# A change to a kernel

A Trainium2 kernel in Tile for eight cores. Each change is traced through the code before it is run; then its result is given, and at the end why.

## The inputs

From the reference program:

~~~python
D_MODEL = 1024
BATCH = 1
SEQ = 256
DEPTH = 2
GRID_W = 64
CTX_LEN = 256
CHUNK = 128
A_GROUP_DIM = 128
A_GROUPS = D_MODEL // A_GROUP_DIM
D_A = A_GROUPS * A_GROUP_DIM
R_HEADS = 4
R_QK_DIM = D_MODEL // 8
R_V_DIM = D_MODEL // 4
D_RQK = R_HEADS * R_QK_DIM
D_RV = R_HEADS * R_V_DIM
D_IN = 2 * D_A + 2 * D_RQK + 2 * D_RV + 2 * D_MODEL
KV_START = 2 * D_A + D_RQK
KV_END = KV_START + D_RQK + D_RV
ROPE_BASE = 10000.0
MOE_GROUPS = 4
EXPERTS_PER_GROUP = 8
N_EXPERTS = MOE_GROUPS * EXPERTS_PER_GROUP
TOP_K = 2
EXPERT_FF = D_MODEL // 2
MOE_BLOCK = 128
EPS = 1e-6
kernel_name = 'hybrid_sgu_retention_hmoe_dit'
_drawn_inputs = setup_float32
def setup_float32(seed: int = 0) -> dict:
    key = jax.random.key(0)
    ks = jax.random.split(key, 24)
    f32 = jnp.float32
    d = D_MODEL
    def nrm(k, shape, s):
        return jax.random.normal(k, shape, f32) * s
    base_logit = jnp.log(2.0 ** (5.0 + jnp.arange(R_HEADS, dtype=f32)) - 1.0)
    return {
        'x': nrm(ks[0], (BATCH, SEQ, d), 1.0),
        'c': nrm(ks[1], (BATCH, d), 1.0),
        'ctx': nrm(ks[2], (BATCH, CTX_LEN, d), 1.0),
        'c_ctx': nrm(ks[3], (d,), 1.0),
        'w_ada': nrm(ks[4], (DEPTH, d, 6 * d), 0.5 * d ** -0.5),
        'b_ada': nrm(ks[5], (DEPTH, 6 * d), 0.02),
        'g_mix': 1.0 + nrm(ks[6], (DEPTH, d), 0.02),
        'g_ffn': 1.0 + nrm(ks[7], (DEPTH, d), 0.02),
        'w_in': nrm(ks[8], (DEPTH, d, D_IN), d ** -0.5),
        'w_s': nrm(ks[9], (DEPTH, A_GROUPS, CHUNK, CHUNK), CHUNK ** -0.5),
        'b_s': 1.0 + nrm(ks[10], (DEPTH, A_GROUPS, CHUNK), 0.02),
        'g_sgu': 1.0 + nrm(ks[11], (DEPTH, D_A), 0.02),
        'decay_logit': base_logit + nrm(ks[12], (DEPTH, 2, R_HEADS), 0.1),
        'w_pa': nrm(ks[13], (DEPTH, D_A, d), D_A ** -0.5),
        'w_pb': nrm(ks[14], (DEPTH, D_RV, d), D_RV ** -0.5),
        'w_out': nrm(ks[15], (DEPTH, d, d), d ** -0.5),
        'w_group': nrm(ks[16], (DEPTH, d, MOE_GROUPS), d ** -0.5),
        'b_group': nrm(ks[17], (DEPTH, MOE_GROUPS), 0.01),
        'w_erouter': nrm(ks[18], (DEPTH, d, N_EXPERTS), d ** -0.5),
        'b_erouter': nrm(ks[19], (DEPTH, N_EXPERTS), 0.01),
        'w1': nrm(ks[20], (DEPTH, N_EXPERTS, d, EXPERT_FF), d ** -0.5),
        'w3': nrm(ks[21], (DEPTH, N_EXPERTS, d, EXPERT_FF), d ** -0.5),
        'w2': nrm(ks[22], (DEPTH, N_EXPERTS, EXPERT_FF, d), EXPERT_FF ** -0.5),
        'g_final': 1.0 + nrm(ks[23], (d,), 0.02),
    }
def setup_float32(seed=0):
    import zlib
    import numpy as np
    out = dict(_drawn_inputs(seed))
    spreads = {}
    factors = {'g_mix': 4.774,
     'g_ffn': 3.173,
     'b_s': 5.356,
     'g_sgu': 8.0,
     'b_group': 8.0,
     'b_erouter': 6.847,
     'g_final': 2.905}
    for name, (base, spread) in spreads.items():
        noise = np.random.default_rng([zlib.crc32(name.encode()), seed]).standard_normal(out[name].shape)
        drawn = base * np.exp(spread * noise) if base else spread * noise
        out[name] = jnp.asarray(drawn.astype(out[name].dtype))
    for name, factor in factors.items():
        out[name] = (out[name] * factor).astype(out[name].dtype)
    return out
def setup_inputs():
    return {k: jnp.asarray(v).astype(jnp.bfloat16) for k, v in setup_float32(0).items()}
~~~

## The kernel

This version passes the check below. Parts that the changes do not touch are left out, as marked.

~~~python
import numpy as np
from concourse import mybir
import concourse.bass as bass
from concourse.kernels.custom_comms import mesh
F32 = mybir.dt.float32
F16 = mybir.dt.float16
BF = mybir.dt.bfloat16
I32 = mybir.dt.int32
AF = mybir.ActivationFunctionType
OP = mybir.AluOpType
AX = mybir.AxisListType
E = mybir.EngineType
# ... lines 13 to 15 left out
CAP = 64
EPS = 1e-6
# ... lines 18 to 26 left out
def _tables():
# ... lines 28 to 30 left out
    rot = np.stack([np.repeat(np.cos(ang), 2, 1).T, np.repeat(np.sin(ang), 2, 1).T], 1).astype(np.float32)
# ... lines 32 to 47 left out
    return dict(rot=rot.astype(np.float16), ex=ex.astype(np.float16), c16=c16, eye=eye)
# ... lines 49 to 51 left out
def _kernel(tc, ins, outs):
    nc = tc.nc
    V, S, P, T = nc.vector, nc.scalar, nc.gpsimd, nc.tensor
    pid = nc.partition_id()
    hv = pid // 2
    jv = pid % 2
    tabs = {k: nc.inline_tensor(v, name="tab_" + k) for k, v in _tables().items()}
    wq = []
    def after(i, first):
        tc.add_manual_dep(i.ins, first.ins.name, mybir.DependencyInfo(mybir.DependencyClass.Sync, mybir.DependencyReason.DATA), reason="order")
# ... lines 62 to 77 left out
    def gather8(dst, src, pat="R p f -> S p R f", aux=False):
        mesh.tile_mesh_allgather_device(tc, dst, src, pat, replica_groups=G8, stream=stream(aux))
    cp = tc.sbuf_pool(name="consts", bufs=1)
# ... lines 81 to 83 left out
    xp = tc.sbuf_pool(name="xch", bufs=3)
    pp = tc.psum_pool(name="ps", bufs=8)
    with cp as cp, wp as wp, ep as ep, ap_ as ac, xp as xp, pp as pp:
        def psum(dt=F32):
            return pp.tile([128, 512 if dt == F32 else 1024], dt, name="ps" if dt == F32 else "psh", tag="ps")
# ... lines 89 to 91 left out
        def rsqrt_act(a):
            S.activation(a, a, AF.Sqrt, scale=1.0 / 1024, bias=epst[:, 0:1])
            V.reciprocal(a, a)
        def warm(src, k):
            pw = psum()
            w = src.shape[-1]
            for i in range(k):
                T.matmul(pw[:, :w], lhsT=src[:, 0:128], rhs=src, start=True, stop=True)
        rows = lambda ap: ap.rearrange("(a p) -> a p", p=128)
        vecA = cp.tile([16, 128], BF, name="vecA")
        S.dma_start(out=vecA[0:8, :], in_=rows(ins["c"][0]))
        S.dma_start(out=vecA[8:16, :], in_=rows(ins["c_ctx"][:]))
        dlb = cp.tile([128, 4], BF, name="dlb")
        S.dma_start(out=dlb[:], in_=ins["decay_logit"][:].rearrange("l d o -> (l d o)").partition_broadcast(128))
        wad0 = ac.tile([128, 8, 256], BF, name="wad0", tag="t4b")
        adv = ins["w_ada"].rearrange("l (k p) c -> l p k c", p=128)
        xin = xp.tile([128, 2, 2, 1024], BF, name="xin", tag="x8")
        for j in range(2):
            nc.sync.dma_start(out=xin[:, 0, j, :], in_=ins["x"][0, j * 128:j * 128 + 128, :])
        for i in range(2):
            nc.sync.dma_start(out=wad0[:, 4 * i:4 * i + 4, :], in_=adv[0][:, 4 * i:4 * i + 4, bass.ds(pid * 256, 256)])
        for j in range(2):
            nc.sync.dma_start(out=xin[:, 1, j, :], in_=ins["ctx"][0, j * 128:j * 128 + 128, :])
        NB = 14
# ... lines 116 to 124 stand in the diff
        ident, swp, tri, ones16 = (c16[:, i, :] for i in range(4))
        vecC = cp.tile([7, 128], BF, name="vecC")
        def load_win(l, names, behind=None):
            win = ins["w_in"][l].rearrange("(k p) c -> p k c", p=128)
            w = {}
            for nm in names:
                if nm in ("w_pa", "w_pb", "w_out"):
                    width, src = 128, ins[nm][l].rearrange("(k p) c -> p k c", p=128)
                else:
                    off, width, idx = {"u": (0, 256, hv), "va": (1024, 256, hv), "q": (2048, 128, hv), "k": (2560, 128, hv), "v": (3072, 256, hv),
                                       "gr": (4096, 256, hv), "ga": (5120, 128, pid), "gb": (6144, 128, pid)}[nm]
                    src = win[:, :, bass.ds(idx * width + off, width)]
                t = wp.tile([128, 8, width], BF, name="w_" + nm, tag="w_" + nm)
                for q in range(2):
                    wdma(t[:, 4 * q:4 * q + 4, :], src[:, 4 * q:4 * q + 4, :], behind=behind)
                w[nm] = t
            return w
        def load_expert(l, e, with_w2=True):
            w1 = ep.tile([128, 8, 512], BF, name="w1", tag="w1", bufs=4)
            w3 = ep.tile([128, 8, 512], BF, name="w3", tag="w3", bufs=4)
            for t, nm in ((w1, "w1"), (w3, "w3")):
                src = ins[nm][l, e].rearrange("(k p) c -> p k c", p=128)
# ... lines 147 to 159 left out
        rot = cp.tile([128, 2, 256], F16, name="rot")
        rotq = cp.tile([128, 2, 128], F16, name="rotq")
# ... lines 162 to 165 left out
        wts = load_win(0, NAMES1[:2])
# ... lines 167 to 180 left out
        ones32 = cp.tile([128, 128], F32, name="ones32")
# ... lines 182 to 184 left out
        mhalf = cp.tile([128, 4], F32, name="mhalf")
# ... lines 186 to 190 left out
        identb = cp.tile([128, 128], BF, name="identb")
# ... lines 192 to 201 left out
        def square(ty):
            S.activation(junk[0][:], xin[:, ty, 0], AF.Square, accum_out=xs[:, ty, 0:1])
            V.tensor_tensor_reduce(out=junk[1][:], in0=xin[:, ty, 1], in1=xin[:, ty, 1], scale=1.0, scalar=0.0, op0=OP.mult, op1=OP.add, accum_out=xs[:, ty, 1:2])
# ... lines 205 to 210 left out
        def transp(ty):
            for kh in range(2):
                px = psum(F16)
                for k in range(4):
                    for j in range(2):
                        T.transpose(px[:, (2 * k + j) * 128:(2 * k + j + 1) * 128], xn[:, ty, j, (4 * kh + k) * 128:(4 * kh + k + 1) * 128], ident)
                pxs.append(px)
        marks = []
        def modulate(ty):
            for k in (0, 4, 1, 5, 2, 6, 3, 7):
                src = pxs[2 * ty + k // 4][:, k % 4 * 256:k % 4 * 256 + 256]
                if k >= 4:
                    S.activation(hT[:, ty, k, :], src, AF.Identity, scale=A1f[:, k, ty:ty + 1], bias=shf[:, k, ty:ty + 1])
                else:
                    i = V.tensor_scalar(out=hT[:, ty, k, :], in0=src, scalar1=A1f[:, k, ty:ty + 1], scalar2=shf[:, k, ty:ty + 1], op0=OP.mult, op1=OP.add)
                    marks.append(i)
# ... lines 227 to 233 stand in the diff
        S.activation(th[:], vA[:], AF.Tanh, scale=0.5)
        V.tensor_scalar(out=th[:], in0=th[:], scalar1=0.5, scalar2=0.5, op0=OP.mult, op1=OP.add)
        V.tensor_tensor(out=cs[:].rearrange("p a b -> p (a b)"), in0=th[:], in1=vA[:], op=OP.mult)
        pm = psum()
        for i in range(2):
            for k in range(8):
                T.matmul(pm[:, 2 * i:2 * i + 2], lhsT=wad0[:, k, i * 128:(i + 1) * 128], rhs=cs[:, :, k], start=(k == 0), stop=(k == 7))
        dec = cp.tile([128, 2, 4, 128], F16, name="dec")
        dl = cp.tile([128, 4], F32, name="dl")
        t4 = cp.tile([128, 4], F32, name="t4")
        V.scalar_tensor_tensor(out=t4[:], in0=dlb[:], scalar=-1.0, in1=dlb[:], op0=OP.mult, op1=OP.min)
        V.tensor_scalar(out=dl[:], in0=dlb[:], scalar1=0.0, scalar2=None, op0=OP.min)
        S.activation(t4[:], t4[:], AF.Exp)
        square(0)
        rstd(0)
        mine0 = cp.tile([128, 4], F32, name="mine0a")
        V.tensor_copy(mine0[:], pm[:, 0:4])
        mf = cp.tile([128, 8, 4], F32, name="mods0a")
        gather8(mf[:], mine0[:])
        square(1)
# ... lines 254 to 266 stand in the diff
        bc8 = lambda o: vd[:, o:o + 8].unsqueeze(2).to_broadcast([128, 8, 2])
        V.tensor_tensor(out=A1f[:], in0=mfv[:, 1], in1=bc8(8), op=OP.add)
        V.scalar_tensor_tensor(out=A1f[:], in0=A1f[:], scalar=1.0, in1=bc8(16), op0=OP.add, op1=OP.mult)
        V.tensor_tensor(out=shf[:], in0=mfv[:, 0], in1=bc8(0), op=OP.add)
        norm(1)
        V.tensor_sub(dl[:], dl[:], t4[:])
        transp(1)
# ... lines 274 to 276 left out
        pxx = psum(BF)
        xobs = []
        def own_block():
            xob = ac.tile([128, 2, 2, 128], BF, name="xob", tag="mT")
            V.tensor_copy(xob[:].rearrange("p t j k -> p (t j) k"), xin[:].rearrange("p t j d -> p (t j) d")[:, :, bass.ds(pid * 128, 128)])
            return xob
        def own_x(xob):
            for t in range(4):
                T.transpose(pxx[:, t * 128:(t + 1) * 128], xob[:, t // 2, t % 2, :], identb[:])
            V.tensor_copy(xT[:].rearrange("p t j k -> p (t j k)"), pxx[:, :512])
        dtmp = {}
        def decay_a(l):
            ta = ac.tile([128, 4, 2, 128], F32, name="ta", tag="t4b")
# ... lines 290 to 310 left out
        def adaln(l, tiles):
# ... lines 312 to 318 left out
            mods = cp.tile([128, 8, 12], F32, name=f"mods{l}")
# ... lines 320 to 322 left out
        def own_mods(l, full, s0):
            o = own[l]
            V.tensor_tensor(out=o[:, s0:6], in0=full[:, :, bass.ds(pid, 1), :].rearrange("p s o c -> p (s o) c"),
                            in1=vc[:, 6 * l + s0:6 * l + 6].unsqueeze(2).to_broadcast([128, 6 - s0, 2]), op=OP.add)
            if s0 == 0:
                V.tensor_scalar(out=A1[:], in0=o[:, 1], scalar1=1.0, scalar2=vc[:, 12 + l:13 + l], op0=OP.add, op1=OP.mult)
        def prep_a(l):
# ... lines 330 to 340 left out
            for ty in range(nt):
# ... lines 342 to 345 left out
                T.matmul(pcb[:, 128 + ty * 128:256 + ty * 128], lhsT=ones32[:], rhs=dg[:], start=True, stop=True)
# ... lines 347 to 349 left out
            gather8(cba[:, :nt * 36], cbs[:, :nt * 36], "R p f -> S (R p) f", aux=True)
            V.tensor_copy(B2b[:, :nt], pcb[:, 128:128 + nt * 128].rearrange("p (t e) -> p t e", t=nt))
            lay[l].update(A2=A2, gt1h=gt1h, wrA=wrA, B2b=B2b, cba=cba)
        def prep_b(l):
# ... lines 354 to 356 left out
            T.matmul(pcs[:, :nt * 36], lhsT=ones32[0:8, :], rhs=lay[l]["cba"][:, :nt * 36], start=True, stop=True)
            for lo, n, src in ((0, 4, slice(0, 4)), (4, 8, bass.ds(hv * 8 + 4, 8))):
                V.tensor_tensor(out=cB[:, :nt, lo:lo + n], in0=pcs[:, :nt * 36].rearrange("p (t e) -> p t e", t=nt)[:, :, src], in1=brb[:, l, src].unsqueeze(1).to_broadcast([128, nt, n]), op=OP.add)
            lay[l]["cB"] = cB
        def layer(l, hT, wts, experts, hook):
            nt = 2 if l == 0 else 1
            n = nt * 128
            M = 2 * n
            NT = 2 * nt
            h_tile = lambda k, j, ty: hT[:, ty, k, j * 128:j * 128 + 128]
            h_all = lambda k: hT[:, :nt, k, :].rearrange("p t (j m) -> p j t m", j=2)
            def x8(nm):
# ... lines 369 to 456 stand in the diff
                for i, (a, t) in enumerate(src):
                    T.matmul(po[:, ty * 256:ty * 256 + 256], lhsT=sc[:, a, :], rhs=v16[:, t, :], start=(i == 0), stop=(i == len(src) - 1))
# ... lines 459 to 481 stand in the diff
                for b in range(2):
# ... lines 483 to 494 stand in the diff
                                       scalar=vc[:, 16 + 2 * l + b:17 + 2 * l + b], in1=bsb[:, 2 * l + b, :].unsqueeze(1).to_broadcast([128, nt, 128]), op0=OP.mult, op1=OP.add)
            ya = ac.tile([128, 512], F16, name="ya", tag="ya")
# ... lines 497 to 503 stand in the diff
                    T.transpose(pot[:, b * n + ty * 128:b * n + ty * 128 + 128], on[:, ty, b * 128:(b + 1) * 128], ident)
            yb = ac.tile([128, 512], F16, name="yb", tag="yb")
            V.scalar_tensor_tensor(out=yb[:, :M], in0=gr[:, :M], scalar=0.5, in1=pot[:, :M], op0=OP.mult, op1=OP.mult)
            ybA = x8("ybA")
            gather8(ybA, yb[:, :M])
# ... lines 509 to 517 stand in the diff
                p_ = psum()
                for k in range(8):
                    T.matmul(p_[:, :M].rearrange("p (j m) -> p j m", j=2), lhsT=wts[nm][:, k, :], rhs=yA[:, k - k % 2:k - k % 2 + 2, (k % 2) * n:(k % 2) * n + n], start=(k == 0), stop=(k == 7))
                V.scalar_tensor_tensor(out=tm[:, ab, :M], in0=sg[:, ab, :M], scalar=1.0, in1=p_[:, :M], op0=OP.add, op1=OP.mult)
            mT = ac.tile([128, 512], F16, name="mT", tag="mT")
            V.tensor_tensor(out=mT[:, :M], in0=tm[:, 0, :M], in1=tm[:, 1, :M], op=OP.add)
            mA = x8("mA")
            gather8(mA, mT[:, :M])
            hook("merged")
            warm(mT[:, :M], 4 * (2 // nt))
# ... lines 528 to 530 left out
            for k in range(8):
                T.matmul(pout[:, :M], lhsT=wts["w_out"][:, k, :], rhs=mA[:, k, :], start=(k == 0), stop=(k == 7))
            for ty in range(nt):
                V.scalar_tensor_tensor(out=xT[:, ty], in0=pout[:, :M].rearrange("p (j t k) -> p j t k", j=2, t=nt)[:, :, ty, :], scalar=d["gt1h"][:, ty:ty + 1], in1=xT[:, ty], op0=OP.mult, op1=OP.add)
            sq = ac.tile([128, 2, 2, 128], BF, name="sq", tag="t2a")
            S.activation(sq[:, :nt], xT[:, :nt], AF.Square)
# ... lines 537 to 552 left out
            tiny = ac.tile([128, 1], F32, name="tiny", tag="tiny")
# ... lines 554 to 613 left out
            pgs = small("pgs", NT)
# ... lines 615 to 634 left out
            for hh in range(4):
                pg_ = psum()
# ... lines 637 to 647 left out
            def up(e, xe=None):
# ... lines 649 to 656 left out
                ta = ac.tile([128, 256], F32, name="ea", tag="ea", bufs=2)
                S.activation(ta[:], p1[:, 0:256], AF.Tanh, scale=0.5)
                V.scalar_tensor_tensor(out=ta[:], in0=ta[:], scalar=1.0, in1=p1[:, 0:256], op0=OP.add, op1=OP.mult)
                at = ac.tile([128, 4, CAP], F16, name="at", tag="at", bufs=2)
# ... lines 661 to 671 left out
            for pr in range(2):
                pc = psum(F16)
# ... lines 674 to 685 left out
            for db in range(8):
                pc = psum()
# ... lines 688 to 690 left out
            def further(e, pmo):
# ... lines 692 to 695 left out
                pg_ = psum()
# ... lines 697 to 702 left out
                pc = psum(F16)
                for t in range(NT):
                    T.transpose(pc[0:CAP, t * 128:(t + 1) * 128], oo[:, t], ident)
                S.copy(cw[0:CAP, 0, :M], pc[0:CAP, :M])
                for hf in range(2):
# ... lines 708 to 710 left out
                    (S.copy if hf == 0 else V.tensor_copy)(y16[0:CAP, 0, hf * 512:(hf + 1) * 512], py[0:CAP, :])
                for db in range(8):
                    pc = psum()
                    T.matmul(pc[:, :M], lhsT=y16[0:CAP, 0, db * 128:(db + 1) * 128], rhs=cw[0:CAP, 0, :M], start=True, stop=True)
                    V.tensor_tensor(out=as_[:, db, :], in0=as_[:, db, :], in1=pc[:, :M], op=OP.add)
# ... lines 716 to 718 left out
                    with tc.If(cnt[e] > CAP):
                        V.tensor_copy(pmo[:], pm_[:, :, e])
                        further(e, pmo)
                        with tc.If(cnt[e] > 2 * CAP):
                            with tc.For_i(0, (cnt[e] - (CAP + 1)) // CAP):
                                further(e, pmo)
# ... lines 725 to 734 stand in the diff
            sq = ac.tile([128, 2, 2, 128], BF, name="sq", tag="t2a")
            S.activation(sq[:, :nt], xT[:, :nt], AF.Square)
            tiny = ac.tile([128, 1], F32, name="tiny", tag="tiny")
            S.activation(tiny[:], ones32[:, 0:1], AF.Sqrt)
            pr = psum()
            for t in range(2 * nt):
                T.matmul(pr[:, t:t + 1], lhsT=sq[:, t % nt, t // nt, :], rhs=onesb[:], start=True, stop=True)
            col = ac.tile([128, 4], F32, name="sscol", tag="sscol")
            V.tensor_copy(col[:, :2 * nt], pr[:, :2 * nt])
            call = ac.tile([128, 8, 4], F32, name="ssall", tag="ssall")
            gather8(call[:, :, :2 * nt], col[:, :2 * nt])
            mid()
            rs = ac.tile([128, 4], F32, name="ssr", tag="ssr")
            V.tensor_reduce(out=rs[:, :2 * nt], in_=call[:, :, :2 * nt].rearrange("p r f -> p f r"), axis=AX.X, op=OP.add)
# ... lines 749 to 755 stand in the diff
                wts.update(load_win(0, NAMES1[4:]))
                for q in range(4):
                    wdma(adr0[:, 2 * q:2 * q + 2, :], adv[0][:, 2 * q:2 * q + 2, bass.ds(pid * 512 + 2048, 512)])
                wts.update(load_win(0, NAMES2))
                pre0.extend([load_expert(0, 0), load_expert(0, 1)])
            elif at == "rotary":
                V.tensor_copy(rotq[:], rot[:, :, bass.ds(jv * 128, 128)])
                decay_b(0)
                xobs.append(own_block())
            elif at == "consts":
                late_constants()
            elif at == "proj":
                own_x(xobs[0])
                mods[0] = adaln(0, [adr0[:, k] for k in range(8)])
                decay_a(1)
                decay_b(1)
            elif at == "merged":
                own_mods(0, mods[0], 2)
                prep_a(0)
            elif at == "stats":
                prep_b(0)
                pre0.extend([load_expert(0, 2), load_expert(0, 3)])
            elif at == "expert" and x == 0:
                for nm, ks, width in (("ga", (0,), 1024), ("gb", (1,), 1024), ("w_pa", (2,), 1024), ("w_pb", (3,), 1024), ("w_out", (4,), 1024), ("gr", (5, 6), 2048), ("u", (7,), 2048)):
                    t = wp.tile([128, width], BF, name="adr1", tag="w_" + nm)
                    for i, k in enumerate(ks):
                        wdma(t[:, i * 768:(i + 1) * 768], adv[1][:, k, bass.ds(pid * 768, 768)])
                        adr1.append(t[:, i * 768:(i + 1) * 768])
                wts1.update(load_win(1, NAMES1[:4]))
            elif at == "combined":
                mods[1] = adaln(1, adr1)
                pace[0] = 3
                wts1.update(load_win(1, NAMES1[4:] + NAMES2))
                pace[0] = 3
# ... lines 790 to 851 stand in the diff
            V.tensor_scalar(out=of[:], in0=xT[:, 0], scalar1=vc[:, 20:21], scalar2=None, op0=OP.mult)
            for j in range(2):
                T.transpose(pf[:, j * 128:(j + 1) * 128], of[:, j], eye32[:])
        rsf = ss_cols(1, out_tokens)
        ob = ac.tile([128, 2, 128], BF, name="ob", tag="hs")
        for j in range(2):
            V.tensor_scalar(out=ob[:, j], in0=pf[:, j * 128:(j + 1) * 128], scalar1=rsf[:, j:j + 1], scalar2=None, op0=OP.mult)
        oall = xp.tile([128, 2, 1024], BF, name="oall", tag="x8")
        gather8(oall[:], ob[:], "R p j c -> S p j (R c)")
        for j in range(2):
            (nc.sync if j == 0 else S).dma_start(out=outs[0][0, j * 128:(j + 1) * 128, :], in_=oall[:, j, :])
~~~

## The check

Each version is built for the chip and then run in the instruction-level simulator with its race detector on. The run must end, and the outputs must be finite and agree with the reference within bounds. A version can fail by a data race, a semaphore race, a deadlock, NaN or inf, wrong values, a read of memory that it has not written, or a refusal by the build. The simulator fills memory that was never written with NaN and refuses most reads of bytes that still belong to an earlier tile. Tile gives a tile its slot at its first write; tiles of one tag take their slots in the order in which the code first writes them, while other ready work may be reordered; a deadlock over slots is found when the kernel is built.

## Change 1, to the kernel above

~~~diff
--- before.py
+++ after.py
@@ -116,9 +116,10 @@
         vecB = cp.tile([NB, 128], BF, name="vecB")
         c16 = cp.tile([128, 4, 128], F16, name="c16")
         P.dma_start(out=c16[:], in_=tabs["c16"][:])
-        vecD = cp.tile([24, 128], BF, name="vecD")
+        vecD = cp.tile([32, 128], BF, name="vecD")
         P.dma_start(out=vecD[0:16, :], in_=rows(ins["b_ada"][0, 0:2048]))
         P.dma_start(out=vecD[16:24, :], in_=rows(ins["g_mix"][0]))
+        P.dma_start(out=vecD[24:32, :], in_=rows(ins["b_ada"][1, 0:1024]))
         for l in range(2):
             P.dma_start(out=vecB[6 * l:6 * l + 6, :], in_=ins["b_ada"][l].rearrange("(s d p) -> s d p", d=8, p=128)[:, bass.ds(pid, 1), :].rearrange("s o p -> (s o) p"))
         P.dma_start(out=vecB[12:14, :], in_=ins["g_mix"][:, bass.ds(pid * 128, 128)])
@@ -227,7 +228,7 @@
         own = [cp.tile([128, 6, 2], F32, name=f"own{l}") for l in range(2)]
         A1 = cp.tile([128, 2], F32, name="A1")
         vc = cp.tile([128, 24], F32, name="vc")
-        vd = cp.tile([128, 24], F32, name="vd")
+        vd = cp.tile([128, 32], F32, name="vd")
         xn = xp.tile([128, 2, 2, 1024], F16, name="xn", tag="x8")
         hT = xp.tile([128, 2, 8, 256], F16, name="hT", tag="x8")
         pxs = []
@@ -254,13 +255,13 @@
         S.activation(t4[:], t4[:], AF.Ln, bias=1.0)
         S.activation(tiny0[:], ones32[:, 0:1], AF.Tanh)
         pvb = psum(BF)
-        T.transpose(pvb[:, 0:24], vecD[:], identb[:24, :24])
-        T.transpose(pvb[:, 24:24 + NB], vecB[:], identb[:NB, :NB])
+        T.transpose(pvb[:, 0:32], vecD[:], identb[:32, :32])
+        T.transpose(pvb[:, 32:32 + NB], vecB[:], identb[:NB, :NB])
         norm(0)
         rstd(1)
         transp(0)
-        V.tensor_copy(vd[:], pvb[:, 0:24])
-        V.tensor_copy(vc[:, 0:NB], pvb[:, 24:24 + NB])
+        V.tensor_copy(vd[:], pvb[:, 0:32])
+        V.tensor_copy(vc[:, 0:NB], pvb[:, 32:32 + NB])
         mfv = mf[:].rearrange("p r f -> p (r f)").rearrange("p (s d c) -> p s d c", s=2, c=2)
         shf = cp.tile([128, 8, 2], F32, name="shf")
         A1f = cp.tile([128, 8, 2], F32, name="A1f")
@@ -369,88 +370,177 @@
                 t = xp.tile([128, 8, 512], F16, name=nm, tag="x8")
                 return t[:].rearrange("p r f -> p (r f)")[:, :8 * M].rearrange("p (r f) -> p r f", r=8)
             kT = ac.tile([128, 2, 2, 128], F16, name="kT", tag="kT")
-            def keys(ty):
-                pk = psum()
-                for k in range(8):
-                    T.matmul(pk[:, :256], lhsT=wts["k"][:, k, :], rhs=hT[:, ty, k, :], start=(k == 0), stop=(k == 7))
-                (V.tensor_copy if ty == 0 else S.copy)(kT[:, :, ty, :], pk[:, :256].rearrange("p (j m) -> p j m", j=2))
-            ho = ac.tile([128, 2, 8, 128], F16, name="ho", tag="t4a")
-            def own_tokens(ty):
-                V.tensor_copy(ho[:, ty], hT[:, ty].rearrange("p k (j m) -> p k j m", j=2)[:, :, bass.ds(jv, 1), :].rearrange("p k o m -> p k (o m)"))
-            hook("start")
-            keys(0)
-            own_tokens(0)
-            if l == 0:
-                keys(1)
-                own_tokens(1)
             qT = ac.tile([128, 256], F16, name="qT", tag="qT")
-            pq = psum()
-            for k in range(8):
-                T.matmul(pq[:, :n], lhsT=wts["q"][:, k, :], rhs=ho[:, :nt, k, :], start=(k == 0), stop=(k == 7))
-            V.tensor_copy(qT[:, :n], pq[:, :n])
             rt = ac.tile([128, 384], F32, name="rt", tag="t2a")
             rt2 = ac.tile([128, 384], F32, name="rt2", tag="t2b")
-            hook("rotary")
-            V.tensor_tensor(out=rt2[:, 0:256].rearrange("p (a b) -> p a b", a=2), in0=kT[:, :, 0, :], in1=rot[:, 0, :].rearrange("p (a b) -> p a b", a=2), op=OP.mult)
-            V.tensor_tensor(out=rt2[:, 256:384], in0=qT[:, 0:128], in1=rotq[:, 0, :], op=OP.mult)
             vg = ac.tile([128, 2, 256], F32, name="vg", tag="t2c")
             st = ac.tile([128, 2, 2], F32, name="st", tag="st")
-            pva = psum()
-            for ty in range(nt):
-                for k in range(8):
-                    T.matmul(pva[:, ty * 256:ty * 256 + 256], lhsT=ho[:, ty, k, :], rhs=wts["va"][:, k, :], start=(k == 0), stop=(k == 7))
-            for ty in range(nt):
-                S.activation(vg[:, ty], pva[:, ty * 256:ty * 256 + 256], AF.Gelu_apprx_tanh, accum_out=st[:, ty, 0:1])
             sqv = ac.tile([128, 256], F32, name="sqv", tag="sqv")
-            for ty in range(nt):
-                S.activation(sqv[:], vg[:, ty], AF.Square, accum_out=st[:, ty, 1:2])
             sta = ac.tile([128, 8, 4], F32, name="sta", tag="sta")
-            gather8(sta[:, :, :2 * nt], st[:, :nt].rearrange("p a b -> p (a b)"))
-            psw = psum()
-            T.matmul(psw[:, 0:256], lhsT=swp, rhs=kT[:, :, 0, :], start=True, stop=True)
-            T.matmul(psw[:, 256:384], lhsT=swp, rhs=qT[:, 0:128], start=True, stop=True)
-            V.tensor_tensor(out=rt[:, 0:256], in0=psw[:, 0:256], in1=rot[:, 1, :], op=OP.mult)
-            V.tensor_tensor(out=rt[:, 256:384], in0=psw[:, 256:384], in1=rotq[:, 1, :], op=OP.mult)
-            V.tensor_tensor(out=kT[:, :, 0, :], in0=rt[:, 0:256].rearrange("p (a b) -> p a b", a=2), in1=rt2[:, 0:256].rearrange("p (a b) -> p a b", a=2), op=OP.add)
-            V.tensor_tensor(out=qT[:, 0:128], in0=rt[:, 256:384], in1=rt2[:, 256:384], op=OP.add)
+            uT = ac.tile([128, 512], F16, name="uT", tag="uT")
+            v16 = ac.tile([128, 4, 256], F16, name="v16", tag="t2d")
+            sc = ac.tile([128, 6, 128], F16, name="sc", tag="sc")
+            mu = ac.tile([128, 2, 2], F32, name="mu", tag="mu")
+            m2 = ac.tile([128, 2], F32, name="m2", tag="m2")
+            vn = ac.tile([128, 2, 256], F16, name="vn", tag="vn")
+            ho = ac.tile([128, 2, 8, 128], F16, name="ho", tag="t4a") if l == 0 else None
+            def gelu_stats(pva):
+                for ty in range(nt):
+                    S.activation(vg[:, ty], pva[:, ty * 256:ty * 256 + 256], AF.Gelu_apprx_tanh, accum_out=st[:, ty, 0:1])
+                for ty in range(nt):
+                    S.activation(sqv[:], vg[:, ty], AF.Square, accum_out=st[:, ty, 1:2])
+                gather8(sta[:, :, :2 * nt], st[:, :nt].rearrange("p a b -> p (a b)"))
+            def rotary_a():
+                V.tensor_tensor(out=rt2[:, 0:256].rearrange("p (a b) -> p a b", a=2), in0=kT[:, :, 0, :], in1=rot[:, 0, :].rearrange("p (a b) -> p a b", a=2), op=OP.mult)
+                V.tensor_tensor(out=rt2[:, 256:384], in0=qT[:, 0:128], in1=rotq[:, 0, :], op=OP.mult)
+            def rotary_b():
+                psw = psum()
+                T.matmul(psw[:, 0:256], lhsT=swp, rhs=kT[:, :, 0, :], start=True, stop=True)
+                T.matmul(psw[:, 256:384], lhsT=swp, rhs=qT[:, 0:128], start=True, stop=True)
+                V.tensor_tensor(out=rt[:, 0:256], in0=psw[:, 0:256], in1=rot[:, 1, :], op=OP.mult)
+                V.tensor_tensor(out=rt[:, 256:384], in0=psw[:, 256:384], in1=rotq[:, 1, :], op=OP.mult)
+                V.tensor_tensor(out=kT[:, :, 0, :], in0=rt[:, 0:256].rearrange("p (a b) -> p a b", a=2), in1=rt2[:, 0:256].rearrange("p (a b) -> p a b", a=2), op=OP.add)
+                V.tensor_tensor(out=qT[:, 0:128], in0=rt[:, 256:384], in1=rt2[:, 256:384], op=OP.add)
+            def scores():
+                psc = psum()
+                for t in range(4):
+                    T.matmul(psc[:, t * 128:(t + 1) * 128], lhsT=kT[:, t // 2, t % 2, :], rhs=qT[:, 0:128], start=True, stop=True)
+                V.tensor_tensor(out=sc[:, 0:4, :].rearrange("p a b -> p (a b)"), in0=psc[:, :512], in1=dec[:, l].rearrange("p a b -> p (a b)"), op=OP.mult)
+            def va_stats():
+                V.tensor_reduce(out=mu[:, :nt], in_=sta[:, :, :2 * nt].rearrange("p (h j) (t s) -> p j t s h", j=2, s=2)[:, bass.ds(jv, 1)].rearrange("p o t s h -> p (o t) s h"), axis=AX.X, op=OP.add)
+                V.tensor_scalar(out=mu[:, :nt], in0=mu[:, :nt], scalar1=1.0 / 1024, scalar2=None, op0=OP.mult)
+                V.tensor_tensor(out=m2[:, :nt], in0=mu[:, :nt, 0], in1=mu[:, :nt, 0], op=OP.mult)
+                V.tensor_tensor(out=mu[:, :nt, 1], in0=mu[:, :nt, 1], in1=m2[:, :nt], op=OP.subtract)
+                V.tensor_scalar(out=mu[:, :nt, 1], in0=mu[:, :nt, 1], scalar1=0.0, scalar2=EPS, op0=OP.max, op1=OP.add)
+                P.tensor_tensor(out=mu[:, :nt, 1], in0=mu[:, :nt, 1], in1=mhalf[:, :nt], op=OP.pow)
+            def gate_a():
+                for ty in range(nt):
+                    V.tensor_scalar(out=vn[:, ty], in0=vg[:, ty], scalar1=mu[:, ty, 0:1], scalar2=mu[:, ty, 1:2], op0=OP.subtract, op1=OP.mult)
             def projT(nm):
                 p_ = psum()
                 for b in range(2):
                     for k in range(8):
                         T.matmul(p_[:, b * n:(b + 1) * n], lhsT=wts[nm][:, k, b * 128:(b + 1) * 128], rhs=ho[:, :nt, k, :], start=(k == 0), stop=(k == 7))
                 return p_[:, :M]
-            uT = ac.tile([128, 512], F16, name="uT", tag="uT")
-            if l == 1:
-                keys(1)
-                S.activation(uT[:, :M], projT("u"), AF.Gelu_apprx_tanh)
-            v16 = ac.tile([128, 4, 256], F16, name="v16", tag="t2d")
-            sc = ac.tile([128, 6, 128], F16, name="sc", tag="sc")
-            def values(j):
-                pvv = psum()
+            def front0():
+                def keys(ty):
+                    pk = psum()
+                    for k in range(8):
+                        T.matmul(pk[:, :256], lhsT=wts["k"][:, k, :], rhs=hT[:, ty, k, :], start=(k == 0), stop=(k == 7))
+                    (V.tensor_copy if ty == 0 else S.copy)(kT[:, :, ty, :], pk[:, :256].rearrange("p (j m) -> p j m", j=2))
+                def own_tokens(ty):
+                    V.tensor_copy(ho[:, ty], hT[:, ty].rearrange("p k (j m) -> p k j m", j=2)[:, :, bass.ds(jv, 1), :].rearrange("p k o m -> p k (o m)"))
+                def values(j):
+                    pvv = psum()
+                    for ty in range(2):
+                        for k in range(8):
+                            T.matmul(pvv[:, ty * 256:ty * 256 + 256], lhsT=h_tile(k, j, ty), rhs=wts["v"][:, k, :], start=(k == 0), stop=(k == 7))
+                    S.copy(v16[:, 2 * j:2 * j + 2, :].rearrange("p a b -> p (a b)"), pvv[:, :512])
                 for ty in range(2):
+                    keys(ty)
+                    own_tokens(ty)
+                pq = psum()
+                for k in range(8):
+                    T.matmul(pq[:, :n], lhsT=wts["q"][:, k, :], rhs=ho[:, :nt, k, :], start=(k == 0), stop=(k == 7))
+                V.tensor_copy(qT[:, :n], pq[:, :n])
+                hook("rotary")
+                rotary_a()
+                pva = psum()
+                for ty in range(nt):
                     for k in range(8):
-                        T.matmul(pvv[:, ty * 256:ty * 256 + 256], lhsT=h_tile(k, j, ty), rhs=wts["v"][:, k, :], start=(k == 0), stop=(k == 7))
-                S.copy(v16[:, 2 * j:2 * j + 2, :].rearrange("p a b -> p (a b)"), pvv[:, :512])
-            values(0)
-            psc = psum()
-            for t in range(4):
-                T.matmul(psc[:, t * 128:(t + 1) * 128], lhsT=kT[:, t // 2, t % 2, :], rhs=qT[:, 0:128], start=True, stop=True)
-            V.tensor_tensor(out=sc[:, 0:4, :].rearrange("p a b -> p (a b)"), in0=psc[:, :512], in1=dec[:, l].rearrange("p a b -> p (a b)"), op=OP.mult)
-            if nt == 2:
+                        T.matmul(pva[:, ty * 256:ty * 256 + 256], lhsT=ho[:, ty, k, :], rhs=wts["va"][:, k, :], start=(k == 0), stop=(k == 7))
+                gelu_stats(pva)
+                rotary_b()
+                values(0)
+                scores()
                 psc2 = psum()
                 for j in range(2):
                     T.matmul(psc2[:, j * 128:(j + 1) * 128], lhsT=kT[:, j, 1, :], rhs=qT[:, 128:256], start=True, stop=True)
                 V.tensor_tensor(out=sc[:, 4:6, :], in0=psc2[:, :256].rearrange("p (a b) -> p a b", a=2), in1=dec[:, l].rearrange("p (j t) i -> p j t i", t=2)[:, :, 0, :], op=OP.mult)
-            values(1)
-            hook("consts")
-            mu = ac.tile([128, 2, 2], F32, name="mu", tag="mu")
-            V.tensor_reduce(out=mu[:, :nt], in_=sta[:, :, :2 * nt].rearrange("p (h j) (t s) -> p j t s h", j=2, s=2)[:, bass.ds(jv, 1)].rearrange("p o t s h -> p (o t) s h"), axis=AX.X, op=OP.add)
-            V.tensor_scalar(out=mu[:, :nt], in0=mu[:, :nt], scalar1=1.0 / 1024, scalar2=None, op0=OP.mult)
-            m2 = ac.tile([128, 2], F32, name="m2", tag="m2")
-            V.tensor_tensor(out=m2[:, :nt], in0=mu[:, :nt, 0], in1=mu[:, :nt, 0], op=OP.mult)
-            V.tensor_tensor(out=mu[:, :nt, 1], in0=mu[:, :nt, 1], in1=m2[:, :nt], op=OP.subtract)
-            V.tensor_scalar(out=mu[:, :nt, 1], in0=mu[:, :nt, 1], scalar1=0.0, scalar2=EPS, op0=OP.max, op1=OP.add)
-            P.tensor_tensor(out=mu[:, :nt, 1], in0=mu[:, :nt, 1], in1=mhalf[:, :nt], op=OP.pow)
+                values(1)
+                hook("consts")
+                va_stats()
+            def front1():
+                ho1 = ac.tile([128, 8, 130], F16, name="ho1", tag="t4a")
+                V.tensor_copy(ho1[:, :, 128:129], d1["sh"][:, :, 0:1])
+                V.tensor_copy(ho1[:, :, 0:128], hT[:, 0, :, 0:256].rearrange("p k (j m) -> p k j m", j=2)[:, :, bass.ds(jv, 1), :].rearrange("p k o m -> p k (o m)"))
+                def keys(ty):
+                    pk = psum()
+                    for k in range(8):
+                        T.matmul(pk[:, :257], lhsT=wts["k"][:, k, :], rhs=hT[:, ty, k, 0:257], start=(k == 0), stop=(k == 7))
+                    return pk
+                def keys_out(ty, pk):
+                    tk = ac.tile([128, 256], F32, name="tk", tag="ea", bufs=2)
+                    V.tensor_tensor(out=tk[:], in0=pk[:, 0:256], in1=rb[:, ty], op=OP.mult)
+                    V.tensor_copy(kb[:, ty:ty + 1], pk[:, 256:257])
+                    o = kT[:, :, ty, :]
+                    i = tk[:].rearrange("p (j m) -> p j m", j=2)
+                    if ty == 0:
+                        V.tensor_scalar(out=o, in0=i, scalar1=kb[:, 0:1], scalar2=None, op0=OP.add)
+                    else:
+                        S.activation(o, i, AF.Identity, bias=kb[:, 1:2])
+                def values(ty):
+                    pvv = psum()
+                    for j in range(2):
+                        for k in range(8):
+                            T.matmul(pvv[:, j * 256:j * 256 + 256], lhsT=hT[:, ty, k, j * 128:j * 128 + 128], rhs=wts["v"][:, k, :], start=(k == 0), stop=(k == 7))
+                    return pvv
+                def values_out(ty, pvv):
+                    for j in range(2):
+                        V.scalar_tensor_tensor(out=v16[:, 2 * j + ty, :], in0=pvv[:, j * 256:j * 256 + 256], scalar=rs1[:, 2 * ty + j:2 * ty + j + 1], in1=bt[:, 1 + ty], op0=OP.mult, op1=OP.add)
+                kb = ac.tile([128, 8], F32, name="kb", tag="kb")
+                rso = ac.tile([128, 1], F32, name="rso", tag="rso")
+                pk = keys(0)
+                pva = psum()
+                for k in range(8):
+                    T.matmul(pva[:, 0:256], lhsT=ho1[:, k, 0:128], rhs=wts["va"][:, k, :], start=(k == 0), stop=(k == 7))
+                pq = psum()
+                for k in range(8):
+                    T.matmul(pq[:, :129], lhsT=wts["q"][:, k, :], rhs=ho1[:, k, 0:129], start=(k == 0), stop=(k == 7))
+                hook("scales")
+                V.tensor_copy(rso[:], rs1[:, bass.ds(jv, 1)])
+                vaN = ac.tile([128, 256], F32, name="vaN", tag="ea", bufs=2)
+                V.scalar_tensor_tensor(out=vaN[:], in0=pva[:, 0:256], scalar=rso[:], in1=bt[:, 0], op0=OP.mult, op1=OP.add)
+                gelu_stats(vaN)
+                hook("rb")
+                keys_out(0, pk)
+                tq = ac.tile([128, 256], F32, name="tq", tag="ea", bufs=2)
+                V.tensor_tensor(out=tq[:, 0:128], in0=pq[:, 0:128], in1=rbo[:], op=OP.mult)
+                V.tensor_copy(kb[:, 2:3], pq[:, 128:129])
+                V.tensor_scalar(out=qT[:, 0:128], in0=tq[:, 0:128], scalar1=kb[:, 2:3], scalar2=None, op0=OP.add)
+                rotary_a()
+                pu = proj1("u", ho1)
+                px = values(0)
+                values_out(0, px)
+                rotary_b()
+                pc = keys(1)
+                tu, ub = scaled(pu, 1.0)
+                for b in range(2):
+                    S.activation(uT[:, b * 128:(b + 1) * 128], tu[:, b], AF.Gelu_apprx_tanh, bias=ub[:, b:b + 1])
+                keys_out(1, pc)
+                px = values(1)
+                va_stats()
+                gate_a()
+                scores()
+                values_out(1, px)
+                return ho1
+            def proj1(nm, ho1):
+                p_ = psum()
+                for b in range(2):
+                    for k in range(8):
+                        T.matmul(p_[:, b * 129:b * 129 + 129], lhsT=wts[nm][:, k, b * 128:(b + 1) * 128], rhs=ho1[:, k, 0:129], start=(k == 0), stop=(k == 7))
+                return p_[:, 0:258].rearrange("p (b m) -> p b m", b=2)
+            def scaled(p_, f):
+                t_ = ac.tile([128, 2, 128], F32, name="tsc", tag="ea", bufs=2)
+                b_ = ac.tile([128, 2], F32, name="bsc", tag="bsc", bufs=2)
+                V.tensor_tensor(out=t_[:], in0=p_[:, :, 0:128], in1=rbo[:].unsqueeze(1).to_broadcast([128, 2, 128]), op=OP.mult)
+                V.tensor_scalar(out=b_[:].unsqueeze(2), in0=p_[:, :, 128:129], scalar1=f, scalar2=None, op0=OP.mult)
+                return t_, b_
+            hook("start")
+            if l == 0:
+                front0()
+            else:
+                ho1 = front1()
             po = psum()
             for ty in range(nt):
                 src = [(t, t) for t in range(4)] if ty == 0 else [(4, 1), (5, 3)]
@@ -459,23 +549,14 @@
             mv = ac.tile([128, 2, 2], F32, name="mv", tag="mv")
             on = ac.tile([128, 2, 256], F16, name="on", tag="on")
             bn = ac.tile([128, 2, 6], F32, name="bn", tag="bn")
-            vn = ac.tile([128, 2, 256], F16, name="vn", tag="vn")
-            nb = ac.tile([128, 2], F32, name="nb", tag="nb")
-            def gate_a():
-                for ty in range(nt):
-                    V.tensor_scalar(out=vn[:, ty], in0=vg[:, ty], scalar1=mu[:, ty, 0:1], scalar2=mu[:, ty, 1:2], op0=OP.subtract, op1=OP.mult)
             def norm_b():
                 for ty in range(nt):
                     V.bn_stats(out=bn[:, ty], in_=po[:, ty * 256:ty * 256 + 256])
                 for ty in range(nt):
                     V.bn_aggr(out=mv[:, ty], in_=bn[:, ty])
                 rsqrt_pool(mv[:, :nt, 1])
-            if l == 1:
-                gate_a()
-                norm_b()
-            else:
+            if l == 0:
                 S.activation(uT[:, :M], projT("u"), AF.Gelu_apprx_tanh)
-                norm_b()
                 gate_a()
             psg = psum()
             def gating():
@@ -483,12 +564,16 @@
                     for ty in range(nt):
                         T.matmul(psg[:, b * n + ty * 128:b * n + ty * 128 + 128], lhsT=vn[:, ty, b * 128:(b + 1) * 128], rhs=wsT[:, 2 * l + b, :], start=True, stop=True)
             gating()
-            pg = projT("gr")
             gr = ac.tile([128, 512], F32, name="gr", tag="t2b")
-            S.activation(gr[:, :M], pg, AF.Tanh, scale=0.5)
-            V.scalar_tensor_tensor(out=nb[:, :nt], in0=mv[:, :nt, 0], scalar=-1.0, in1=mv[:, :nt, 1], op0=OP.mult, op1=OP.mult)
-            for ty in range(nt):
-                S.activation(on[:, ty], po[:, ty * 256:ty * 256 + 256], AF.Identity, scale=mv[:, ty, 1:2], bias=nb[:, ty:ty + 1])
+            if l == 0:
+                pg = projT("gr")
+            else:
+                ts, bs = scaled(proj1("gr", ho1), 1.0)
+                pg = ac.tile([128, 256], F32, name="pgs", tag="sqv")
+                for b in range(2):
+                    V.tensor_scalar(out=pg[:, b * 128:(b + 1) * 128], in0=ts[:, b], scalar1=bs[:, b:b + 1], scalar2=None, op0=OP.add)
+            S.activation(gr[:, :M], pg[:, :M], AF.Tanh, scale=0.5)
+            norm_b()
             sy = ac.tile([128, 512], F32, name="sy", tag="t2a")
             for b in range(2):
                 V.scalar_tensor_tensor(out=sy[:, b * n:(b + 1) * n].rearrange("p (t k) -> p t k", t=nt), in0=psg[:, b * n:(b + 1) * n].rearrange("p (t k) -> p t k", t=nt),
@@ -497,7 +582,9 @@
             V.tensor_tensor(out=ya[:, :M], in0=sy[:, :M], in1=uT[:, :M], op=OP.mult)
             yaA = x8("yaA")
             gather8(yaA, ya[:, :M])
-            V.scalar_tensor_tensor(out=gr[:, :M], in0=gr[:, :M], scalar=1.0, in1=pg, op0=OP.add, op1=OP.mult)
+            for ty in range(nt):
+                V.tensor_scalar(out=on[:, ty], in0=po[:, ty * 256:ty * 256 + 256], scalar1=mv[:, ty, 0:1], scalar2=mv[:, ty, 1:2], op0=OP.subtract, op1=OP.mult)
+            V.scalar_tensor_tensor(out=gr[:, :M], in0=gr[:, :M], scalar=1.0, in1=pg[:, :M], op0=OP.add, op1=OP.mult)
             pot = psum(F16)
             for b in range(2):
                 for ty in range(nt):
@@ -509,9 +596,18 @@
             sg = ac.tile([128, 2, 512], F16, name="sg", tag="t2e")
             for ab, nm in ((0, "ga"), (1, "gb")):
                 pg_ = psum()
-                for k in range(8):
-                    T.matmul(pg_[:, :M], lhsT=wts[nm][:, k, :], rhs=h_all(k), start=(k == 0), stop=(k == 7))
-                S.activation(sg[:, ab, :M], pg_[:, :M], AF.Tanh, scale=0.5)
+                if l == 0:
+                    for k in range(8):
+                        T.matmul(pg_[:, :M], lhsT=wts[nm][:, k, :], rhs=h_all(k), start=(k == 0), stop=(k == 7))
+                    S.activation(sg[:, ab, :M], pg_[:, :M], AF.Tanh, scale=0.5)
+                else:
+                    for k in range(8):
+                        T.matmul(pg_[:, :257], lhsT=wts[nm][:, k, :], rhs=hT[:, 0, k, 0:257], start=(k == 0), stop=(k == 7))
+                    tg = ac.tile([128, 256], F32, name="tg", tag="ea", bufs=2)
+                    bg = ac.tile([128, 2], F32, name="bg", tag="bsc", bufs=2)
+                    V.tensor_tensor(out=tg[:], in0=pg_[:, 0:256], in1=rb[:, 0], op=OP.mult)
+                    V.tensor_scalar(out=bg[:, 0:1], in0=pg_[:, 256:257], scalar1=0.5, scalar2=None, op0=OP.mult)
+                    S.activation(sg[:, ab, :M], tg[:], AF.Tanh, scale=0.5, bias=bg[:, 0:1])
             hook("proj")
             tm = ac.tile([128, 2, 512], F32, name="tm", tag="t4b")
             for ab, nm, yA in ((0, "w_pa", yaA), (1, "w_pb", ybA)):
@@ -725,10 +821,12 @@
             hook("combined")
             ar = x8("arec")
             mesh.tile_mesh_alltoall_device(tc, ar, as_, "R p S f -> S p R f", replica_groups=G8, stream=stream(False))
+            hook("sent")
             warm(as_[:, 7, :], 8 * (2 // nt))
             pz = psum()
             for r in range(8):
                 T.matmul(pz[:, :M], lhsT=ident, rhs=ar[:, r, :], start=(r == 0), stop=(r == 7))
+            hook("summed")
             for ty in range(nt):
                 V.scalar_tensor_tensor(out=xT[:, ty], in0=pz[:, :M].rearrange("p (j t k) -> p j t k", j=2, t=nt)[:, :, ty, :], scalar=own[l][:, 5, ty:ty + 1], in1=xT[:, ty], op0=OP.mult, op1=OP.add)
         def ss_cols(nt, mid):
@@ -749,7 +847,7 @@
             rsqrt_act(rs[:, :2 * nt])
             return rs
         adr0 = ep.tile([128, 8, 512], BF, name="adr0", tag="w2", bufs=4)
-        pre0, pre1, wts1, mods, adr1 = [], [], {}, {}, []
+        pre0, pre1, wts1, mods, adr1, d1 = [], [], {}, {}, [], {}
         def hook0(at, x=None):
             if at == "start":
                 load_tables()
@@ -790,62 +888,69 @@
                 for e in range(3):
                     pre1.append(load_expert(1, e))
                 pre1.append(load_expert(1, 3))
+            elif at == "sent":
+                own_mods(1, mods[1], 0)
+                V.tensor_tensor(out=d1["sh"][:], in0=mods[1][:, 0], in1=bc8(24), op=OP.add)
+                V.tensor_copy(hR[:, :, :, 256:257], d1["sh"][:].rearrange("p k t -> p t k").unsqueeze(3))
+                d1["shB"] = ac.tile([128, 8, 2, 128], F16, name="shB", tag="t4b")
+                V.tensor_copy(d1["shB"][:], d1["sh"][:].unsqueeze(3).to_broadcast([128, 8, 2, 128]))
+            elif at == "summed":
+                shift_products(0)
         def hook1(at, x=None):
-            if at == "rotary":
-                scales(1)
-                normalize(1)
+            if at == "scales":
+                scales()
+            elif at == "rb":
+                V.tensor_copy(rb[:], prb[:, :512].rearrange("p (t m) -> p t m", t=2))
+                V.tensor_copy(rbo[:], rb[:, 0, bass.ds(jv * 128, 128)])
             elif at == "proj":
                 prep_a(1)
             elif at == "stats":
                 prep_b(1)
+        d1["sh"] = cp.tile([128, 8, 2], F16, name="sh1")
+        hR = xp.tile([128, 2, 8, 258], F16, name="hR", tag="x8")
+        bt = ac.tile([128, 3, 256], F16, name="bt", tag="t2e")
+        pbs = []
+        def shift_products(i):
+            pb = psum()
+            for a, (nm, ty) in enumerate(((("va", 0), ("v", 0)), (("v", 1),))[i]):
+                for k in range(8):
+                    T.matmul(pb[:, a * 256:a * 256 + 256], lhsT=d1["shB"][:, k, ty, :], rhs=wts1[nm][:, k, :], start=(k == 0), stop=(k == 7))
+            pbs.append(pb)
         layer(0, hT, wts, pre0, hook0)
-        own_mods(1, mods[1], 0)
         hA = ac.tile([128, 2, 256], F16, name="hA", tag="hs")
-        hR = xp.tile([128, 2, 8, 256], F16, name="hR", tag="x8")
         sq = ac.tile([128, 2, 2, 128], BF, name="sq", tag="t2a")
         xf = xT[:].rearrange("p t j k -> p t (j k)")
         S.activation(hA[:, 0], xf[:, 0], AF.Identity, scale=A1[:, 0:1])
-        gather8(hR[:, 0], hA[:, 0])
+        gather8(hR[:, 0, :, 0:256], hA[:, 0])
         S.activation(sq[:, 0], xT[:, 0], AF.Square)
         V.tensor_tensor(out=sq[:, 1], in0=xT[:, 1], in1=xT[:, 1], op=OP.mult)
         pr = psum()
         for t in range(4):
             T.matmul(pr[:, t:t + 1], lhsT=sq[:, t // 2, t % 2, :], rhs=onesb[:], start=True, stop=True)
-        col = ac.tile([128, 6], F32, name="col", tag="col")
-        V.tensor_copy(col[:, 4:6], own[1][:, 0])
-        V.tensor_copy(col[:, 0:4], pr[:, 0:4])
-        call = cp.tile([128, 8, 6], F32, name="call")
+        col = ac.tile([128, 4], F32, name="col", tag="col")
+        V.tensor_copy(col[:], pr[:, 0:4])
+        call = cp.tile([128, 8, 4], F32, name="call")
         gather8(call[:], col[:])
         S.activation(hA[:, 1], xf[:, 1], AF.Identity, scale=A1[:, 1:2])
-        gather8(hR[:, 1], hA[:, 1])
+        gather8(hR[:, 1, :, 0:256], hA[:, 1])
         tiny = ac.tile([128, 1], F32, name="tiny", tag="tiny")
         S.activation(tiny[:], ones32[:, 0:1], AF.Sqrt)
-        warm(sq[:].rearrange("p t j k -> p (t j k)"), 10)
+        shift_products(1)
+        S.copy(bt[:, 0:2].rearrange("p a b -> p (a b)"), pbs[0][:, :512])
+        S.copy(bt[:, 2], pbs[1][:, :256])
         rs1 = ac.tile([128, 4], F32, name="rs1", tag="rs")
-        V.tensor_reduce(out=rs1[:], in_=call[:, :, 0:4].rearrange("p r f -> p f r"), axis=AX.X, op=OP.add)
-        rsqrt_act(rs1[:])
         dgr = ac.tile([128, 4, 128], F16, name="dgr", tag="uT")
-        rb = ac.tile([128, 2, 256], F16, name="rb", tag="yb")
+        rb = ac.tile([128, 2, 256], F16, name="rb", tag="rb")
+        rbo = ac.tile([128, 128], F16, name="rbo", tag="rbo")
         prb = psum()
-        def scales(ty):
-            for j in range(2):
-                t = 2 * ty + j
+        def scales():
+            V.tensor_reduce(out=rs1[:], in_=call[:].rearrange("p r f -> p f r"), axis=AX.X, op=OP.add)
+            rsqrt_act(rs1[:])
+            S.activation(tiny[:], ones32[:, 0:1], AF.Gelu_apprx_tanh)
+            for t in range(4):
                 V.tensor_scalar(out=dgr[:, t], in0=ident, scalar1=rs1[:, t:t + 1], scalar2=None, op0=OP.mult)
-            T.matmul(prb[:, ty * 256:ty * 256 + 256], lhsT=ones16, rhs=dgr[:, 2 * ty:2 * ty + 2].rearrange("p a b -> p (a b)"), start=True, stop=True)
-        hT1 = xp.tile([128, 2, 8, 256], F16, name="hT1", tag="x8")
-        def normalize(ty):
-            V.tensor_copy(rb[:, ty], prb[:, ty * 256:ty * 256 + 256])
-            for kh in range(2):
-                hk = hR[:, ty, kh * 4:kh * 4 + 4, :]
-                V.tensor_tensor(out=hk, in0=hk, in1=rb[:, ty].unsqueeze(1).to_broadcast([128, 4, 256]), op=OP.mult)
-                for k in range(kh * 4, kh * 4 + 4):
-                    if k in (0, 1, 4):
-                        S.activation(hT1[:, ty, k, :], hR[:, ty, k, :], AF.Identity, bias=call[:, k, 4 + ty:5 + ty])
-                    else:
-                        V.tensor_scalar(out=hT1[:, ty, k, :], in0=hR[:, ty, k, :], scalar1=call[:, k, 4 + ty:5 + ty], scalar2=None, op0=OP.add)
-        scales(0)
-        normalize(0)
-        layer(1, hT1, wts1, pre1, hook1)
+            T.matmul(prb[:, :512], lhsT=ones16, rhs=dgr[:].rearrange("p a b -> p (a b)"), start=True, stop=True)
+        layer(1, hR, wts1, pre1, hook1)
         of = ac.tile([128, 2, 128], F32, name="of", tag="t2b")
         pf = psum()
         def out_tokens():
~~~

### Trace

1. The hunks in order.
 - `vecD` goes 24→32 rows (`b_ada[1, 0:1024]`), and `vd` goes 24→32 columns. `pvb` is split at 32 instead of 24.
 - The front of `layer` is cut into `front0` and `front1`. `front1` works on un-normalised `hR` with a shift column. New tiles are `ho1`, `kb`, `rso`, `vaN`, `tk`, `tq`, `tsc`, `bsc`.
 - `norm_b` moves, `nb` goes, `on` becomes a Vector op, and layer 1 gets `pgs` in tag `sqv`.
 - The gates `ga`/`gb` get a 257-column form.
 - Hooks `sent` and `summed` are added.
 - The tail has `hR` [128,2,8,258], `bt` in `t2e`, `shB` in `t4b`, `rb`/`rbo` under their own tags, `scales()` as one step, and no `hT1`.

2. `vecD`/`vd`. `T.transpose(pvb[:, 0:32], vecD[:], identb[:32, :32])` gives 128×32, and `vecB` follows in columns 32 to 45. All 32 rows are loaded: 0:16, 16:24, 24:32. `vd[:, 24+k]` at partition p is `b_ada[1, k*128+p]`, the layer-1 shift bias, just as `vd[:, 0:8]` is added to `mfv[:, 0]` for layer 0. `bc8(24)` reads 24:32, which lies inside the tile.

3. Is the shift right? `mods[1]` is indexed in `own_mods` as `[p, s, d, c]` with s of 6, so `mods[1][:, 0]` is [128,8,2]. It is set at `combined`, and `hook("combined")` precedes `hook("sent")`. `d1["sh"]` is created before `layer(0, …)` and written at `sent`. `hR[:, :, :, 256:257]` is [128,2,8,1], and the source `p t k` with `unsqueeze(3)` matches. `shB` [8,2,128] in fp16 is 4096 bytes, equal to the 4096 of `wad0` in tag `t4b`.

4. Slots of `x8` (3). `hR` now takes its slot at `sent`, after `arec`. At worst `as_` and `arec` hold the other two, if `as_` is in this tag; its line is left out. Their releases need `warm` and the `pz` sum, neither of which waits for `hR`. An earlier third tenant would be read only by work already written above, so no cycle shows. In layer 1 the order is `hR`, `yaA`, `ybA`, then `mA`. The last reads of `hR` are the `ga`/`gb` matmuls, which precede `gather8(mA, …)` and do not depend on `mA`. That closes.

5. Are unwritten bytes of `hR` read? Columns 0:256 come from two gathers and column 256 from the `sent` copy; column 257 is never written. Readers take `0:257`, `0:256` or `j*128:j*128+128`. `ho1` is [8,130]: 0:128 and 128:129 are written, and `0:129` or `0:128` is read. `kb` columns 0, 1, 2 are written before use. `bg[:, 1]` is never read. Rows of 258 fp16 put the strided gather destination at a 516-byte step; `sta[:, :, :2 * nt]` at nt=1 is also a strided gather destination, so the form is not new to the helper.

6. Algebra of layer 1. Before, h = hR·rb + shift. Now W·h = rb·(W·hR) + W·shift.
 - Keys: `pk[:, 0:256]*rb[:, ty]` plus `pk[:, 256:257]`, where column 256 of type ty holds that type's shift.
 - Queries: `rbo` is `rb[:, 0, jv*128…]`, and `ho1` column 128 is `sh` of type 0.
 - Values have tokens on partitions: the scale is `rs1[:, 2*ty+j]`. `rs1` column t comes from `sq[:, t // 2, t % 2]`, so 2*ty+j agrees. The destination `v16[:, 2*j+ty]` agrees with layer 0's `2*j:2*j+2` over ty.
 - Shift rows: `pbs[0]` holds va/0 and v/0, `pbs[1]` holds v/1, so `bt[:, 1+ty]` is right. `shB` is constant along its last dimension, so each output row is the shift product.
 - `va`: `rso` is `rs1[:, jv]`, the own block of type 0.
 - Gates: tanh(0.5·tg + 0.5·bias), with `bg` already halved.
 - `gr`: `ts + bs` with factor 1.0, then tanh with scale 0.5. `uT` takes `ub` as bias.
 All six agree.

7. `scales()` as one step: `prb` column t*128+m is `rs1[m, t]` on every partition, because `ones16` sums diagonals. `rb` views it as (t, 256), so `rb[:, ty]` runs over j then m, the order of the 256 tokens. `dgr` shares tag `uT`: it is written in hook `scales`, and `uT` is first written later in `front1`. The only reader of `dgr` is the `prb` matmul, already issued by then.

8. PSUM. `pk[:, :257]` is 1028 bytes, and `proj1` fills 258 fp32, both within one bank. Groups in one bank (b=0 then b=1; a=0 then a=1) run one after another, each finished before the next `start=True`. The Trainium skill's PSUM page says `first_mm` clears bits, not data, so the finished group keeps its sums.

9. Do the eight `ps` slots deadlock? First writes in layer 1 run `pk`, `pva`, `pq`, `prb`, `pu`, `px`, `psw`, `pc`, `px`, `psc`. Suppose none were released when the ninth, `px`, wants a slot. `pva` is read by `vaN`, which needs `rs1` and `bt`; `prb` is read by `rb`; `pk` by `keys_out(0, pk)`. All of these precede it in the code and need no later bank. `pbs` are freed by the two `S.copy` lines before layer 1. No cycle.

10. Tag `ea`, two slots: `vaN`, `tk`, `tq`, `tu`, `tk`, `ts`, `tg`, `tg`. The third, `tq`, needs `vaN` or the first `tk` free, which takes the Gelu read or the `kT` write, both already issued. `tu` needs the first `tk` read by the `kT` write. The second `tk` needs `tq` read. `ts` needs the two `uT` activations. Each is earlier in the code. `bsc` likewise: `ub`, `bs`, `bg`, `bg`.

11. Other shared tags. `bt` (1536 bytes) is first written after layer 0's `sg`, and its last read in `values_out(1, px)` precedes layer 1's `sg`. `shB` ends at `shift_products(1)`, before layer 1's `tm`. `pgs` reuses `sqv` after both Squares. `gr` takes `t2b` after `rotary_b` has read `rt2`.

12. Are weights ready for `shift_products(0)`? `wts1` is filled at `expert` (`NAMES1[:4]`) and at `combined` (`NAMES1[4:] + NAMES2`), both before `summed`. So `va` and `v` exist and their loads are ordered by the tiles.

13. Layer 0 reorder. `norm_b` now follows `gr`'s Tanh and still precedes the reads of `mv` in `on`. `on` = (po − mean)·rstd equals the old scale and bias form. `nb` is gone with both its uses in the printed lines. `gate_a` runs after `va_stats` in both layers, and in layer 0 `late_constants` still precedes `gating`.

14. Operand legality. Vector ops with a PSUM `in0` take SBUF for `in1` (`rb`, `rbo`, `bt`, `gr` against `pgs`). The skill's PSUM page allows at most one PSUM tensor input, and each op has at most one. No GpSimd op touches PSUM. Writes to PSUM come from the PE only.

15. Space and names. Growth is about 1 KiB for `rb`, 256 bytes for `rbo`, 192 for three `hR` slots and some small tiles; the total cannot be formed from the printed lines. `rb`, `bt`, `rs1` are read in `layer` as outer names; the printed lines never rebind them there, and the left-out ones cannot be judged.

16. No fault was found. The riskiest new access is `hR` written partly at `sent` and partly by gathers and read as `0:257`; it closes because the copy to `256:257` and the gathers to `0:256` together cover exactly the read range. What remains open is SBUF space and lines left out. The forecast is a pass.

Verdict before the run: it passes the check (chance of passing: 82 in 100).

### Result

The version passed the check.

## Why change 1 passed

A near version deadlocked:

~~~text
concourse.bass_interp.DeadlockException: Deadlock detected!
Tile yb_3251 (needed by I-3252, InstTensorScalarPtr from kernel.py::593) is waiting for a slot of tag 'yb' (without tag= or offset=, a tile's tag is its name) of pool 'acts' (bufs=1); all of that tag's slots are held by rb_3018.
Tile sa2_3371 (needed by I-3373, InstRemoteDMABroadcastHostgenTriggerAnt from custom_comms/mesh.py::135) is waiting for a slot of tag 'x8' of pool 'xch' (bufs=3); all of that tag's slots are held by mA_3336, yaA_3239, ybA_3253.
If the tiles on a line above must be live at the same time, raise bufs= for their tag or give some of them another tag.
[cut]
~~~

From that version to this one:

~~~diff
--- before.py
+++ after.py
@@ -941,5 +941,5 @@
         rs1 = ac.tile([128, 4], F32, name="rs1", tag="rs")
         dgr = ac.tile([128, 4, 128], F16, name="dgr", tag="uT")
-        rb = ac.tile([128, 2, 256], F16, name="rb", tag="yb")
+        rb = ac.tile([128, 2, 256], F16, name="rb", tag="rb")
         rbo = ac.tile([128, 128], F16, name="rbo", tag="rbo")
         prb = psum()
~~~

The easiest place to break is the lifetime of `rb`. Before the change it used `tag="yb"` safely: its last reader was `normalize(1)`, called at hook `rotary`, well before `yb` is first written. The change makes `rb` live longer. The gates now run `V.tensor_tensor(out=tg[:], in0=pg_[:, 0:256], in1=rb[:, 0], op=OP.mult)` for `ga` and `gb`, and both stand after the Vector write `V.scalar_tensor_tensor(out=yb[:, :M], ...)`.

With one slot, that write needs `rb` released, and `rb` is released only after reads that the code places later. The message says so: `yb_3251` waits for a slot of tag `yb`, `bufs=1`, held by `rb_3018`. The one line that differs, `tag="rb"`, gives `rb` a slot of its own.

The message does not name the instruction that keeps `rb` alive; of its printed readers only the two gate multiplies stand behind the `yb` write on Vector, and every other one feeds `yb`. The second line, `sa2_3371` waiting on `x8` held by `mA_3336`, `yaA_3239` and `ybA_3253`, is likely a consequence: the gather into `ybA` sends `yb`, the one into `mA` sends `mT`, which needs it, and `yaA` is held until the `w_pa` matmuls, which the code places after the gates, have read it.

The rule comes from the message and the check: a tile takes its slot at its first write, and a slot frees only after every reader of its holder.

On a chip. No chip run of this version is shown, and a pass in the simulator leaves that open.

The trace in hindsight. Step 1 noted "`rb`/`rbo` under their own tags", but no step asked what the old tag `yb` would have done; step 11 walked the shared tags without it, and step 15 gave only the 1 KiB that `rb` costs under its own tag. The deciding steps were 4, 9 and 10, whose slot orders recount correctly.

Step 11, "after both Squares": `pgs` exists in layer 1 only, where `range(nt)` gives one Square. Step 14 lists "`gr` against `pgs`" among ops with a PSUM `in0`: both are SBUF tiles in layer 1. Step 6 ends "All six agree" after seven bullets; the algebra in each is right and only the count is off.

The pass settles the open doubts of steps 15 and 16 on SBUF space and left-out lines, for the build and simulator. Steps 4 and 15 leaned on left-out lines.

To carry over. When a change moves work so that a tile is read later than before, list the tiles sharing its tag and, with `bufs=1`, check that its last read still stands before the next one's first write.
